# A change to a kernel

A Trainium2 kernel in Tile. Each change is traced through the code before it is run; then its result is given, and at the end why.

## The inputs

From the reference program:

~~~python
D_MODEL = 1024
BATCH = 1
SEQ = 256
DEPTH = 2
CHUNK = 64
N_A_LAYERS = DEPTH // 2
N_B_LAYERS = DEPTH - N_A_LAYERS
N_DENSE_FFN = (DEPTH + 1) // 2
N_MOE_FFN = DEPTH // 2
DEEPNORM_ALPHA = (2.0 * DEPTH) ** 0.25
DEEPNORM_BETA = (8.0 * DEPTH) ** -0.25
LN_EPS = 1e-5
RET_HEADS = 4
RET_QK_DIM = D_MODEL // RET_HEADS
RET_V_WIDTH = 2 * D_MODEL
RET_V_DIM = RET_V_WIDTH // RET_HEADS
RET_IN_WIDTH = 2 * D_MODEL + 2 * RET_V_WIDTH
ROPE_BASE = 10000.0
SB_HEADS = 16
SB_HEAD_DIM = D_MODEL // SB_HEADS
SB_QBLOCK = 128
D_FF = 2816
N_EXPERTS = 8
TOP_K = 2
D_EXPERT = 3584
D_MIX = D_MODEL
ATTN_WIDTH = D_MIX // 2
ATTN_HEAD_DIM = 64
ATTN_HEADS = ATTN_WIDTH // ATTN_HEAD_DIM
DILATED_PATTERNS = ((128, 1), (512, 4), (2048, 16))
ROPE_THETA = 10000.0
MLSTM_WIDTH = D_MIX - ATTN_WIDTH
MLSTM_HEADS = 4
MLSTM_HEAD_DIM = MLSTM_WIDTH // MLSTM_HEADS
MLSTM_CHUNK = 128
MLSTM_CONV = 5
PROJ_COLS = 3 * ATTN_WIDTH + 4 * MLSTM_WIDTH + 4 * MLSTM_HEADS
FFN_CONV = 3
def setup_inputs(seed=0):
    out = dict(first_inputs(seed))
    for name, value in second_inputs(seed + 1).items():
        if name != "x":
            out[name + "_2"] = value
    return out
def setup_inputs(seed=0):
    import zlib
    import numpy as np
    out = dict(_drawn_inputs(seed))
    spreads = {}
    factors = {'mlstm_conv_b_2': 2.986, 'mlstm_head_g_2': 2.669, 'ffn_post_g_2': 3.598}
    for name, (base, spread) in spreads.items():
        noise = np.random.default_rng([zlib.crc32(name.encode()), seed]).standard_normal(out[name].shape)
        drawn = base * np.exp(spread * noise) if base else spread * noise
        out[name] = __import__('jax').numpy.asarray(drawn.astype(out[name].dtype))
    for name, factor in factors.items():
        out[name] = (out[name] * factor).astype(out[name].dtype)
    return out
~~~

## The kernel

This version passes the check below. Parts that the changes do not touch are left out, as marked.

~~~python
import math
from contextlib import ExitStack
import numpy as np
import concourse.bass as bass
import concourse.tile as tile
from concourse import mybir
from concourse._compat import with_exitstack
F32 = mybir.dt.float32
F32R = mybir.dt.float32r
BF = mybir.dt.bfloat16
I32 = mybir.dt.int32
U32 = mybir.dt.uint32
AF = mybir.ActivationFunctionType
OP = mybir.AluOpType
PSUM = bass.MemoryType.PSUM
S, D = 256, 1024
KC = D // 128
ALPHA = 4.0 ** 0.25
LN_EPS = 1e-5
RMS_EPS = 1e-6
NEG = -1e30
RH = 4
FT = 22
# ... lines 24 to 29 stand in the diff
        self.pairs = pairs
        self.free = [(pool, "b%d" % i, len(units)) for i in range(count)]
        self.n_load = self.n_h = self.n_l = self.n_get = self.n_done = 0
        self.rt, self.ht, self.held = {}, {}, {}
    def widen(self, slots):
        self.free = slots + self.free
    def take(self, i, name, dt=F32R):
# ... lines 37 to 39 left out
        return s[0].tile([128, UNIT], dt, tag=s[1], name=name), s
    def spare(self, i):
        return sum(i < s[2] for s in self.free)
# ... lines 43 to 56 left out
    def split_h(self):
# ... lines 58 to 63 left out
        self.nc.scalar.activation(h, self.rt[i][0], AF.Copy)
# ... lines 65 to 93 left out
    def done(self):
        self.free += self.held.pop(self.n_done)
        self.n_done += 1
def bcast(ap, n):
    return bass.AP(tensor=ap.tensor, offset=ap.offset, ap=[[0, 128], [1, n]])
def tok(t):
    return slice(t * 128, t * 128 + 128)
def half(f):
    return slice(f * 512, f * 512 + 512)
class Net:
    PAIRS, BUFS = 5, 13
    def __init__(self, ctx, tc, a):
        self.ctx, self.tc, self.nc, self.a = ctx, tc, tc.nc, a
        def pool(name, bufs, **k):
            return ctx.enter_context(tc.tile_pool(name=name, bufs=bufs, **k))
        self.ring = pool("ring", 1)
        self.gl, self.xt, self.xT = pool("gl", 1), pool("xt", 1), pool("xT", 1)
        self.sm = pool("sm", 2)
        self.ps = pool("ps", 1, space=PSUM)
        ctx.enter_context(tc.manual_schedule())
    def prepare(self, units):
        self.W = Stream(self.nc, self.ring, self.PAIRS, self.BUFS, units)
    def psA(self):
        return self.ps.tile([128, 2, 512], F32, tag="A", name="pa", bufs=2)
    def psP(self, shape, dt=F32):
        return self.ps.tile(shape, dt, tag="P", name="pp", bufs=4)
    def small(self, n, tag):
        return self.sm.tile([128, n], F32, tag=tag, name=tag)
    def load(self, pool, ap, shape, name):
        t = pool.tile(shape, F32, tag=name, name=name)
        self.nc.gpsimd.dma_start(t, ap)
        return t
    def consts(self):
# ... lines 127 to 130 left out
        self.slot = self.load(gl, a["c_slot"], [128, 128], "slot")
# ... lines 132 to 135 left out
        wr = self.sm.tile([128, KC, E], F32, tag="z", name="wr")
        nc.gpsimd.dma_start(wr, a["moe_w_router"])
        self.wr = gl.tile([128, KC, 2 * E], F32R, name="wrs")
        nc.gpsimd.tensor_copy(self.wr[:, :, :E], wr)
        nc.gpsimd.tensor_tensor(self.wr[:, :, E:], wr, self.wr[:, :, :E].bitcast(F32), op=OP.subtract)
        self.fold = self.load(gl, a["c_fold"], [2 * E, E], "fold")
        self.rot2 = self.load(gl, a["c_rot2"], [128, 2, 2, 32], "rot2")
        self.eps_ln = gl.tile([128, 1], F32, name="eps_ln")
        nc.vector.memset(self.eps_ln, LN_EPS)
# ... lines 145 to 153 stand in the diff
    def mm3(self, out, pairs):
        n = len(pairs)
        for i, (w, x) in enumerate(pairs):
            self.nc.tensor.matmul(out, lhsT=w, rhs=x, start=(i == 0), stop=(i == n - 1))
    def get8(self):
        return [x.rearrange("p (k c) -> p k c", k=KC) for x in self.W.get()]
    def projA(self, between=None, apart=False):
        h, l = self.get8()
        ps = [self.psP([128, S]) for _ in range(2)] if apart else self.psP([128, 2, S])
        for c in range(2):
            if c and between:
                between(ps)
            s = tok(c)
            self.mm3(ps[c] if apart else ps[:, c, :], [p for k in range(KC) for p in (
# ... lines 168 to 173 stand in the diff
        self.mm3(ps[:, t, :], [p for k in range(KC) for p in (
            (self.xh[:, k, s], h[:, k, :]), (self.xh[:, k, s], l[:, k, :]), (self.xl[:, k, s], h[:, k, :]))])
    def projB(self):
        w = self.get8()
        ps = self.psP([128, 2, 256])
        for t in range(2):
            self.tokB(ps, w, t)
        self.W.done()
        return ps
    def out_unit(self, acc, w, yh, yl, u, t, first, last):
        h, l = (x.rearrange("p (k c) -> p k c", k=2) for x in w)
        s = tok(t)
        for kk in range(2):
            k = 2 * u + kk
            for i, (x, ww) in enumerate(((yh, h), (yh, l), (yl, h))):
                for f in range(2):
                    self.nc.tensor.matmul(acc[:, f, :], lhsT=x[:, k, s], rhs=ww[:, kk, half(f)],
                                          start=(first and kk == 0 and i == 0), stop=(last and kk == 1 and i == 2))
    def proj_out(self, yh, yl, n, joint):
        accs = [self.psA(), self.psA()]
        m = 4
        for u in range(n - m):
# ... lines 196 to 198 left out
            self.W.done()
            self.W.advance()
        self.tail(accs, [(yh, yl, u) for u in range(n - m, n)], n == m, joint)
    def tail(self, accs, items, first, joint, hooks=()):
        m = len(items)
        ws = [self.W.get() for _ in range(m)]
        for i, (yh, yl, u) in enumerate(items):
            if i < len(hooks):
                hooks[i]()
            self.out_unit(accs[0], ws[i], yh, yl, u, 0, first and i == 0, i == m - 1)
        self.W.advance()
        joint.stats(0, accs[0])
        accs[1] = accs[1] or self.psA()
        for i, (yh, yl, u) in enumerate(items):
            self.out_unit(accs[1], ws[i], yh, yl, u, 1, first and i == 0, i == m - 1)
            self.W.done()
# ... lines 215 to 220 left out
    def head(self, joint, table, n=4):
        ws, ps = [], []
        for i in range(n):
            if i == n - 1:
                joint.trans(1)
                self.nc.scalar.preload_act_table_set(table + "_and_others")
            ws.append(self.get8())
            ps.append(self.psP([128, 2, 256]))
            self.tokB(ps[i], ws[i], 0)
        self.W.advance()
        for i in range(n):
# ... lines 232 to 238 stand in the diff
            nc.scalar.activation(x, ps, AF.Copy)
            return x
        def flip(x):
            pt = self.psP([128, 2, S])
            for c in range(2):
                for t in range(2):
                    nc.tensor.transpose(pt[:, c, tok(t)], x[:, t, tok(c)], self.ident)
            return pt
        k = 0
        for ps in first:
            x = copied(ps)
            if last is not None:
                yield flip(last)
            last = x
            k += 1
        ps = self.projA()
# ... lines 255 to 261 stand in the diff
        r = self.small(n, tag)
        self.nc.vector.reciprocal(r, sd)
        return r
# ... lines 265 to 270 stand in the diff
        fh, fl = (x.rearrange("p k s -> p (k s)") for x in (self.xh, self.xl))
        for p in range(4):
            s = half(p)
            nc.sync.dma_start(xr[:, s], a["xT"][:, s])
            nc.sync.dma_start(t[:, s], W.units[0][:, s])
        for p in range(4):
            s = half(p)
            self.split(fh[:, s], fl[:, s], xr[:, s])
            self.split(h[:, s], l[:, s], t[:, s])
        W.ht[0] = (h, l)
        W.held[0] = [sh, sl]
        W.free += [sx, sw]
        W.n_load = W.n_h = W.n_l = 1
        W.fill()
        W.advance()
        self.x = self.xt.tile([128, 2, D], F32, name="x")
        nc.sync.dma_start(self.x, a["x"])
    def rotary(self, ps, out, cos, sin, scale, pool):
        nc = self.nc
        t1 = pool.tile([128, 2, S], F32, tag="wk", name="t1", bufs=2)
        t2 = pool.tile([128, 2, S], F32, tag="wk", name="t2", bufs=2)
        for t, cs in ((t1, cos), (t2, sin)):
            nc.vector.scalar_tensor_tensor(t, ps, scale, cs[:, None, :].to_broadcast([128, 2, S]),
                                           op0=OP.mult, op1=OP.mult)
        nc.gpsimd.tensor_tensor(out[:, 0, :], t1[:, 0, :], t2[:, 1, :], op=OP.subtract)
        nc.gpsimd.tensor_tensor(out[:, 1, :], t2[:, 0, :], t1[:, 1, :], op=OP.add)
    def retention(self):
        nc, tc, a = self.nc, self.tc, self.a
        W = self.W
        with tc.tile_pool(name="r1", bufs=1) as p, tc.tile_pool(name="r2", bufs=2) as w:
            cs = self.load(p, a["c_rot1"], [128, 2, S], "cs")
            ds = p.tile([128, 2, RH, 384], F32, tag="ds", name="ds")
            dec, sc = ds[:, 0], ds[:, 1]
            nc.gpsimd.dma_start(dec, a["c_decay"])
            qk = p.tile([128, 2, RH, 2, S], F32, tag="b0", name="qk")
            v = p.tile([128, 2, 2 * D], F32, tag="b1", name="v")
            onT = p.tile([128, 16, S], F32, tag="b2", name="onT")
            def scores(h):
                ps = self.psP([128, 384])
                for i in range(2):
                    nc.tensor.matmul(ps[:, :256], lhsT=qk[:, 1, h, i, :128], rhs=qk[:, 0, h, i, :],
                                     start=(i == 0), stop=(i == 1))
                for i in range(2):
                    nc.tensor.matmul(ps[:, 256:], lhsT=qk[:, 1, h, i, 128:], rhs=qk[:, 0, h, i, 128:],
                                     start=(i == 0), stop=(i == 1))
                nc.vector.tensor_tensor(sc[:, h, :], ps, dec[:, h, :], op=OP.mult)
            on = {}
            def pv(h, t):
                ps = self.psP([128, 512])
                vs = half(h)
                if t == 0:
                    nc.tensor.matmul(ps, lhsT=sc[:, h, :128], rhs=v[:, 0, vs], start=True, stop=True)
                else:
                    nc.tensor.matmul(ps, lhsT=sc[:, h, 128:256], rhs=v[:, 0, vs], start=True, stop=False)
                    nc.tensor.matmul(ps, lhsT=sc[:, h, 256:], rhs=v[:, 1, vs], start=False, stop=True)
                st = self.sm.tile([128, 6], F32, tag="st1", name="st1")
                nc.vector.bn_stats(st, ps)
                mv = self.small(2, "mv")
                nc.vector.bn_aggr(mv, st)
                r = self.rstd(mv[:, 1:2], self.eps_ln, 1.0)
                on[h, t] = w.tile([128, 512], F32, tag="wk", name="on")
                nc.vector.tensor_scalar(on[h, t], ps, mv[:, 0:1], r, op0=OP.subtract, op1=OP.mult)
            def tr(h, t):
                o = on.pop((h, t))
                ps = self.psP([128, 4, 128])
                for j in range(4):
                    nc.tensor.transpose(ps[:, j, :], o[:, tok(j)], self.ident)
# ... lines 338 to 344 stand in the diff
            todo = []
            for h in range(RH):
                for u in range(2):
                    ps = self.projB()
                    c = h * 512 + u * 256
                    nc.scalar.activation(v[:, :, c:c + 256], ps, AF.Copy)
                    for f in todo:
                        f()
                    todo = []
                    if u == 0:
                        scores(h)
                        if h > 0:
                            pv(h - 1, 0)
                            todo = [lambda h=h: (pv(h - 1, 1), tr(h - 1, 0))]
                    elif h > 0:
                        todo = [lambda h=h: tr(h - 1, 1)]
                    W.advance()
            pv(3, 0)
# ... lines 363 to 369 stand in the diff
                    nc.scalar.preload_act_table_set("silu_and_others")
                    joint = LayerNorm(self, p, w, 0, "ds")
                sg = w.tile([128, 2, S], F32, tag="wk", name="sg")
                nc.scalar.activation(sg, ps, AF.Silu)
                nc.vector.tensor_tensor(sg, sg, onT[:, 2 * j:2 * j + 2, :], op=OP.mult)
                self.split(yh[:, 2 * j:2 * j + 2, :], yl[:, 2 * j:2 * j + 2, :], sg)
                W.advance()
            self.proj_out(yh, yl, 8, joint)
            return joint
    def ffn(self, joint0):
        nc, tc, W = self.nc, self.tc, self.W
        with tc.tile_pool(name="f1", bufs=1) as p, tc.tile_pool(name="f2", bufs=2) as w:
# ... lines 382 to 388 stand in the diff
                self.split(yh[:, j, :], yl[:, j, :], sg)
                W.advance()
            self.proj_out(yh, yl, FT // 2, joint)
            return joint
    def stick(self, joint0):
        nc, tc, a, W = self.nc, self.tc, self.a, self.W
        self.span = ExitStack()
        inner = ExitStack()
        o = self.shared = self.span.enter_context(tc.tile_pool(name="s0", bufs=1))
# ... lines 398 to 400 left out
        p = inner.enter_context(tc.tile_pool(name="s1", bufs=1))
        w = inner.enter_context(tc.tile_pool(name="s2", bufs=2))
# ... lines 403 to 412 left out
        def z(c):
            A = self.psA()
            za[c] = A
            for j in range(2):
                r = slice(64 * j, 64 * j + 64)
                nc.tensor.matmul(A[:, j, :256], lhsT=kT[r, c, :128], rhs=qT[r, c, :], start=True, stop=True)
                nc.tensor.matmul(A[:, j, 256:384], lhsT=kT[r, c, 128:], rhs=qT[r, c, 128:], start=False, stop=True,
                                 skip_group_check=True)
            e = w.tile([128, 2, 384], F32, tag="e", name="e")
            nc.scalar.activation(e, A[:, :, :384], AF.Abs)
            nc.scalar.activation(e, e, AF.Exp, scale=-1.0)
            nc.scalar.activation(e, e, AF.Ln, bias=1.0)
            nc.vector.scalar_tensor_tensor(e, A[:, :, :384], 0.0, e, op0=OP.max, op1=OP.add)
            d = e.rearrange("p j (b t) -> p j b t", b=3)[:, :, 0::2, :]
            nc.gpsimd.tensor_tensor(d, d, mask[:, None, None, :].to_broadcast([128, 2, 2, 128]), op=OP.mult)
            spt[c] = e, [w.tile([128, 2, 384], F32R, tag=x, name=x, bufs=1) for x in ("sh", "sl")]
# ... lines 429 to 432 left out
        def between(c):
            A, sp = za.pop(c), spt.pop(c)
            def mm(o, l, r):
                nc.tensor.matmul(o, lhsT=l, rhs=r, start=False, stop=True, skip_group_check=True)
            for j in range(2):
                mm(A[:, j, :128], self.identb, negb)
                mm(A[:, j, 256:384], self.identb, negb)
            for x in sp:
                for j in range(2):
                    mm(A[:, j, :256], triN, x[:, j, :256])
                    mm(A[:, j, 128:256], oneN, x[:, j, 256:])
                    mm(A[:, j, 256:384], triN, x[:, j, 256:])
            wt[c] = w.tile([128, 2, 384], F32, tag="w", name="w")
            nc.scalar.activation(wt[c], A[:, :, :384], AF.Exp)
        def pv(c):
            x = wt.pop(c)
            ps = self.psP([128, S])
            for j in range(2):
                r = slice(64 * j, 64 * j + 64)
                hd = slice(c * 128 + 64 * j, c * 128 + 64 * j + 64)
                nc.tensor.matmul(ps[r, :], lhsT=v[:, 0, hd], rhs=x[:, j, :256], start=True, stop=False,
                                 skip_group_check=True)
                nc.tensor.matmul(ps[r, 128:], lhsT=v[:, 1, hd], rhs=x[:, j, 256:], start=False, stop=True,
                                 skip_group_check=True)
            self.split(oh[:, c, :], ol[:, c, :], ps)
        first = self.head(joint0, "natural_log_exp")
        for u in range(3):
            nc.scalar.activation(v[:, :, u * 256:u * 256 + 256], next(first), AF.Copy)
            W.advance()
        kx = w.tile([128, 2, 384], F32, tag="w", name="kx")[:, :, :256]
        nc.scalar.activation(kx, next(first), AF.Copy)
        for u in range(1, 8):
            W.advance()
            i = u // 2
            def query(ps, c):
                nc.scalar.activation(qT[:, 2 * i + c, :], ps[c], AF.Copy, scale=0.125)
            def first_block(ps):
                if u == 1:
                    pk = self.psP([128, 2, S])
                    for c in range(2):
                        for t in range(2):
                            nc.tensor.transpose(pk[:, c, tok(t)], kx[:, t, tok(c)], self.ident)
                    nc.scalar.activation(kT[:, :2, :], pk, AF.Copy)
                query(ps, 0)
            if u % 2:
                query(self.projA(first_block, True), 1)
            else:
                nc.scalar.activation(kT[:, 2 * i:2 * i + 2, :], self.projA(), AF.Copy)
# ... lines 481 to 484 left out
            if c > 1:
                pv(c - 2)
            if c > 0:
                between(c - 1)
        W.advance()
        wv, ps = self.get8(), self.psP([128, 2, 256])
# ... lines 491 to 493 left out
        pv(5)
        self.tokB(ps, wv, 1)
        W.done()
        nc.scalar.activation(v[:, :, 768:], ps, AF.Copy)
        between(6)
        parts(7)
        joint = LayerNorm(self, o, w, 2, "kT")
        def last():
            pv(6)
            pv(7)
# ... lines 504 to 506 left out
        self.tail([self.psA(), None], [(oh, ol, u) for u in range(4)], True, joint,
                  [lambda: None, lambda: between(7), last])
        return joint
    def open_moe(self):
        W = self.W
        self.mp = p = self.span.enter_context(self.tc.tile_pool(name="m1", bufs=1))
        self.moe_i = i = W.n_get
        end = i + 6 * E * SL
        W.widen([(p, "yy", i + 44), (p, "acc", i + 46), (p, "more", end)])
        W.fill()
    def moe(self, joint0):
        nc, tc, a, W = self.nc, self.tc, self.a, self.W
        with self.span:
            p, o = self.mp, self.shared
            end = self.moe_i + 6 * E * SL
# ... lines 522 to 524 left out
            def wide(name):
                return o.tile([128, 2, D], F32R, tag=name, name="x3" + name)
            X3[0] = wide("oh"), wide("ol")
# ... lines 528 to 540 left out
            def logits(t):
                ps = self.psP([2 * E, 128])
                self.mm3(ps, [(self.wr[:, k, :], x[:, k, tok(t)]) for k in range(KC) for x in (self.xh, self.xl)])
                nc.scalar.activation(lt[:, t, :], ps, AF.Copy)
                ps = self.psP([128, E])
                nc.tensor.matmul(ps, lhsT=lt[:, t, :], rhs=self.fold, start=True, stop=True)
                nc.scalar.activation(lg[:, t, :], ps, AF.Copy)
            def route(t):
# ... lines 549 to 553 left out
                nc.vector.tensor_tensor(sel[:, t, :], s1[:, 0, t, :], s1[:, 1, t, :], op=OP.add)
            def high_part(t):
                nc.scalar.activation(X3[0][0][:, t, :], x[:, t, :], AF.Copy)
            def low_part(t):
                h, l = X3[0]
                nc.vector.tensor_tensor(l[:, t, :], x[:, t, :], h[:, t, :].bitcast(F32), op=OP.subtract)
            logits(0)
            high_part(0)
            joint0.trans(1)
            route(0)
# ... lines 564 to 570 stand in the diff
            nc.vector.tensor_tensor(pw[:, :, 0:1], top[:, :, 1:2], top[:, :, 0:1], op=OP.subtract)
            nc.scalar.preload_act_table_set("exp_and_others")
            nc.scalar.activation(pw[:, :, 0:1], pw[:, :, 0:1], AF.Exp)
            nc.scalar.preload_act_table_set("silu_and_others")
            ps = self.psP([128, 3, E])
            nc.tensor.matmul(ps[:, 0, :], lhsT=low, rhs=sel[:, 0, :], start=True, stop=True)
# ... lines 577 to 580 left out
            nc.vector.scalar_tensor_tensor(posm, ps[:, :2, :], 1.0, sel, op0=OP.add, op1=OP.mult)
            nc.vector.tensor_scalar(posm, posm, -1.0, None, op0=OP.add)
            def onehot(dst, e, base):
                for t in range(2):
                    if base:
                        nc.vector.tensor_scalar(dst[:, t], slot, float(base), posm[:, t, e:e + 1],
                                                op0=OP.add, op1=OP.is_equal)
                    else:
                        nc.vector.tensor_scalar(dst[:, t], slot, posm[:, t, e:e + 1], None, op0=OP.is_equal)
            PM, XG = {}, {}
            def onehots(pr):
                PM[pr] = p.tile([128, 2, 2, 128], F32R, tag="PM", name="PM", bufs=2)
# ... lines 593 to 598 left out
            def gather(dh, dl, src, n, kk, wide=False):
                A = self.psA() if wide else None
                qs = [A[:, i, :].rearrange("p (j c) -> p j c", j=2) if wide else self.psP([128, 2, n])
                      for i in range(2)]
                for x, q in zip(X3[0], qs):
                    for j in range(2):
                        k = 2 * kk + j
                        for t in range(2):
                            nc.tensor.matmul(q[:, j, :], lhsT=x[:, t, tok(k)], rhs=src(t),
                                             start=(t == 0), stop=(t == 1))
                nc.scalar.activation(dh[:, 2 * kk:2 * kk + 2, :], qs[0], AF.Copy)
                nc.vector.tensor_copy(dl[:, 2 * kk:2 * kk + 2, :], qs[1])
            def regather(new=True):
                if new:
                    X3[0] = wide("oh"), wide("ol")
# ... lines 614 to 616 left out
            def gather_step(pr, kk, wide=False):
                if kk == 0:
                    XG[pr] = self.new_xT() if pr % 2 else (
                        o.tile([128, KC, S], F32R, tag="kT", name="xgh"),
                        p.tile([128, KC, S], F32R, tag="xgl", name="xgl"))
                gather(XG[pr][0], XG[pr][1], lambda t: PM[pr][:, t], 256, kk, wide)
                if kk == 3:
                    n = (2 * pr + 1 if pr < 3 else E) * 6 * SL
                    W.widen([(o, t, self.moe_i + n + (26, 26, 8, -14)[pr]) for t in ("oh", "ol")])
            def gates():
                nc.vector.tensor_scalar(pw[:, :, 1:2], pw[:, :, 0:1], 1.0, None, op0=OP.add)
                nc.vector.reciprocal(pw[:, :, 2:3], pw[:, :, 1:2])
                nc.vector.tensor_tensor(pw[:, :, 3:4], pw[:, :, 0:1], pw[:, :, 2:3], op=OP.mult)
                for t in range(2):
                    nc.vector.tensor_scalar(gate[:, t, :], s1[:, 0, t, :], pw[:, t, 2:3], None, op0=OP.mult)
                    nc.vector.scalar_tensor_tensor(gate[:, t, :], s1[:, 1, t, :], pw[:, t, 3:4], gate[:, t, :],
                                                   op0=OP.mult, op1=OP.add)
            def slot_gate(dst, src, e):
# ... lines 635 to 638 left out
                nc.scalar.activation(dst, q, AF.Copy)
            def back(dst, src):
# ... lines 641 to 643 left out
                nc.scalar.activation(dst, q, AF.Copy)
            def mm_in(q, xh, xl, h, l, k0, nk=4):
                h = h.rearrange("p (k c) -> p k c", k=nk)
                l = l.rearrange("p (k c) -> p k c", k=nk)
                for kk in range(nk):
                    k = k0 + kk
                    for i, (x, ww) in enumerate(((xh, h), (xh, l), (xl, h))):
                        nc.tensor.matmul(q, lhsT=x[:, k, :], rhs=ww[:, kk, :], start=(k == 0 and i == 0),
                                         stop=(k == KC - 1 and i == 2))
            def mm_out(A, hh, hl, h, l, s, k0, nk=2):
                h = h.rearrange("p (k c) -> p k c", k=nk)
                l = l.rearrange("p (k c) -> p k c", k=nk)
                for kk in range(nk):
                    k = k0 + kk
                    for i, (x, ww) in enumerate(((hh, h), (hh, l), (hl, h))):
# ... lines 659 to 662 left out
            def act(g, u, y):
                nc.scalar.activation(y, g, AF.Silu)
                nc.vector.tensor_tensor(y, y, u, op=OP.mult)
# ... lines 666 to 668 left out
            def turn(y, hh, hl):
                q = self.psP([128, 4, 128])
                for j in range(4):
                    nc.tensor.transpose(q[:, j, :], y[:, tok(j)], self.ident)
                self.split(hh, hl, q)
            def scaled(A, sg):
                yy = p.tile([128, 2, D], F32R, tag="yy", name="yy")
                yh, yl = yy[:, 0, :], yy[:, 1, :]
                for q, s in A:
                    nc.scalar.activation(yh[:, s], q, AF.Copy, scale=sg)
                    nc.vector.scalar_tensor_tensor(yl[:, s], q, sg, yh[:, s].bitcast(F32),
                                                   op0=OP.mult, op1=OP.subtract)
                return yh, yl
            def sums(n):
                A = [self.psA() for _ in range(n)]
# ... lines 684 to 686 left out
            def combine(P, yh, yl, t, wide, first=False):
                q = self.psA() if wide else None
                for f in range(2):
                    r = q[:, f, :] if wide else self.psP([128, 512])
                    for i, y in enumerate((yh, yl)):
                        nc.tensor.matmul(r, lhsT=P[:, t, :], rhs=y[:, half(f)], start=(i == 0), stop=(i == 1))
                    if not wide:
                        o = acc[:, t, half(f)]
                        nc.vector.tensor_tensor(o, r, o, op=OP.add)
                if wide:
                    o, q = acc[:, t, :], q.rearrange("p f c -> p (f c)")
                    if first:
                        nc.vector.tensor_copy(o, q)
                    else:
                        nc.vector.tensor_tensor(o, q, o, op=OP.add)
            def overflow():
# ... lines 703 to 705 left out
                gh, gl = (ov_x[:, i * D:i * D + D].rearrange("p (k s) -> p k s", k=KC) for i in range(2))
                P2 = p.tile([128, 2, 2, 128], F32R, tag="PM", name="P2", bufs=2)[:, :, 0]
# ... lines 708 to 714 left out
                X3[0] = wide("oh"), wide("ol")
                with tc.If(most > 128):
                    regather(False)
                    for e in range(E):
                        onehot(P2, e, 128)
                        back(T2, P2)
                        sg = sgate[:, E + e:E + e + 1]
                        ov_r = p.tile([128, UNIT], F32, tag="yy", name="ov_r")[:, :D]
                        slot_gate(sg, P2, e)
# ... lines 724 to 735 left out
                        yh, yl = scaled(A[1], sg)
# ... lines 737 to 740 left out
            for st in [(e, s) for e in range(E) for s in range(SL)] + [None]:
                if st is not None:
# ... lines 743 to 748 left out
                    xh, xl = (t[:, :, tok(e % 2)] for t in XG[e // 2])
                    g = self.psP([128, 512])
                    for hf in range(2):
# ... lines 752 to 754 left out
                        mm_in(g, xh, xl, *W.get(), 4 * hf)
                        W.done()
# ... lines 757 to 773 left out
                if st is not None:
                    u = self.psP([128, 512])
                    for hf in range(2):
                        mm_in(u, xh, xl, *W.get(), 4 * hf)
                        W.done()
# ... lines 779 to 784 left out
                    if e == E - 1 and 2 <= s < 6:
                        c = (slice(None), s // 4, half(s % 2))
                        nc.gpsimd.tensor_scalar(x[c], x[c], ALPHA, None, op0=OP.mult)
                        nc.gpsimd.tensor_tensor(acc[c], acc[c], x[c], op=OP.add)
# ... lines 789 to 822 left out
    def hybrid(self, l, joint0):
        nc, tc, a, W = self.nc, self.tc, self.a, self.W
        with tc.tile_pool(name="h1", bufs=1) as p, tc.tile_pool(name="h2", bufs=2) as w:
# ... lines 826 to 836 left out
            cs = self.rot2
            gs = p.tile([128, 2, KC, 100], F32R, tag="at", name="gs")
            gh, gl = gs[:, 0], gs[:, 1]
            negm = p.tile([128, 2, 128], BF, name="negm")
            qk = p.tile([128, 2, 4, S], F32, tag="qk", name="qk")
# ... lines 842 to 845 left out
            sg = p.tile([128, 2, 512], F32, tag="sg", name="sg")
# ... lines 847 to 885 left out
            at = p.tile([128, 4, 2, S], F32, tag="at", name="at")
            dn = {}
            def rotated(ps):
                x = w.tile([128, 2, 4, 2, 32], F32, tag="cv", name="ro")
                t1, t2 = (w.tile([128, 2, 8, 32], F32, tag="wk", name=n) for n in ("t1", "t2"))
# ... lines 891 to 893 left out
                t1, t2 = (t.rearrange("p t (h i) d -> p t h i d", i=2) for t in (t1, t2))
# ... lines 895 to 906 left out
            def attend(n):
# ... lines 908 to 919 left out
                if n > 0:
                    nc.scalar.activation(at[:, 2 + (n - 1) % 2], A[:, 0, :].rearrange("p (t s) -> p t s", t=2), AF.Copy)
# ... lines 922 to 925 left out
                for t in range(2):
                    nc.vector.tensor_tensor_reduce(x[:, t, :], ps[:, t, :], bias[:, t, :], 1.0, -3e38, op0=OP.add,
                                                   op1=OP.max, accum_out=m[:, t:t + 1])
                nm = self.small(2, "nm")
                nc.vector.tensor_scalar(nm, m, -1.0, None, op0=OP.mult)
# ... lines 931 to 933 left out
            def normalise(n):
# ... lines 935 to 937 left out
                nc.vector.tensor_tensor(x, x, d[:, :, None].to_broadcast([128, 2, S]), op=OP.mult)
            def pv(c):
                ps = self.psP([128, S])
                for j in range(2):
                    hd = slice((2 * c + j) * 64, (2 * c + j) * 64 + 64)
                    for jt in range(2):
                        nc.tensor.matmul(ps[64 * j:64 * j + 64, :], lhsT=v[:, jt, hd], rhs=at[:, 2 + j, jt, :],
                                         start=(jt == 0), stop=(jt == 1), skip_group_check=True)
                self.split(ya[0][:, c, :], ya[1][:, c, :], ps)
            Dt = {}
            def gates(h):
                A = self.psA()
                f, b = h, 32 + h
                def row(r, c0, c1):
                    q = slice(0, 4) if r < 32 else slice(32, 36)
                    return negid[q, r:r + 1].to_broadcast([4, 128]), M[q, c0:c1]
                def mm(o, lr, start):
                    nc.tensor.matmul(o, lhsT=lr[0], rhs=lr[1], start=start, stop=True, skip_group_check=True)
# ... lines 956 to 966 left out
            def mscores(h):
                ps = self.psP([128, 2, S])
                for t in range(2):
                    nc.tensor.matmul(ps[:, t, :], lhsT=mqk[:, 4 + h, tok(t)], rhs=mqk[:, h, :], start=True, stop=True)
                x = Dt[h]
                k = 0.25 * 128.0 ** -0.5
                for i, c0, c1, t, s0 in ((0, 0, 256, 0, 0), (0, 256, 384, 1, 128), (1, 0, 128, 0, 0),
                                         (1, 128, 384, 1, 0)):
                    nc.vector.scalar_tensor_tensor(x[:, i, c0:c1], ps[:, t, s0:s0 + c1 - c0], k, x[:, i, c0:c1],
                                                   op0=OP.mult, op1=OP.mult)
            ssq = p.tile([128, 8], F32, name="ssq")
            def mout(h):
# ... lines 979 to 998 left out
                for t in range(2):
                    y = mix[:, t, tok(h)]
                    nc.vector.tensor_scalar(y, o(0, t)[:, :128], r[:, 0, t:t + 1], None, op0=OP.mult)
                    nc.vector.scalar_tensor_tensor(y, o(1, t)[:, :128], r[:, 1, t:t + 1], y, op0=OP.mult, op1=OP.add)
                    j = w.tile([128, 128], BF, tag="junk1", name="junk1")
                    nc.scalar.activation(j, y, AF.Square, accum_out=ssq[:, 2 * h + t:2 * h + t + 1])
            def conv(ps, i, u):
                y = w.tile([128, 2, S], F32, tag="cv", name="cv")
                ks = [cw[:, 4 * i + 2 * u + c, :] for c in range(2)]
                for c, k in enumerate(ks):
                    nc.scalar.activation(y[:, c, :], ps[:, c, :], AF.Identity, scale=k[:, 2:3], bias=k[:, 5:6])
                return ps, y, ks, mqk[:, 4 * i + 2 * u:4 * i + 2 * u + 2, :]
            def taps(ps, y, ks, dst):
                for j, (o, s) in ((0, (slice(2, S), slice(0, S - 2))), (1, (slice(1, S), slice(0, S - 1))),
                                  (3, (slice(0, S - 1), slice(1, S))), (4, (slice(0, S - 2), slice(2, S)))):
                    for c, k in enumerate(ks):
                        nc.vector.scalar_tensor_tensor(y[:, c, o], ps[:, c, s], k[:, j:j + 1], y[:, c, o],
                                                       op0=OP.mult, op1=OP.add)
                th = w.tile([128, 2, S], F32, tag="wk", name="th")
                nc.scalar.activation(th, y, AF.Tanh, scale=0.5)
                return dst, th, y
            def silu(dst, th, y):
                nc.vector.scalar_tensor_tensor(dst, th, 1.0, y, op0=OP.add, op1=OP.mult)
# ... lines 1022 to 1024 left out
            def mnorm():
                nc.scalar.preload_act_table_set("sqrt_and_others")
                nc.scalar.activation(rs, ssq, AF.Sqrt, scale=4.0 / 128, bias=eps4)
                nc.vector.reciprocal(rs, rs)
            def gated(i, ps):
                c = slice(256 * i, 256 * i + 256)
                nc.scalar.activation(sg[:, :, c], ps, AF.Tanh, scale=0.5)
                nc.vector.scalar_tensor_tensor(sg[:, :, c], sg[:, :, c], 1.0,
                                               hg[:, None, c].to_broadcast([128, 2, 256]), op0=OP.add, op1=OP.mult)
            def mfinal(i):
                for h in (2 * i, 2 * i + 1):
                    for t in range(2):
                        y = mix[:, t, tok(h)]
                        nc.vector.scalar_tensor_tensor(y, y, rs[:, 2 * h + t:2 * h + t + 1], sg[:, t, tok(h)],
                                                       op0=OP.mult, op1=OP.mult)
            first = self.head(joint0, "natural_log_exp")
# ... lines 1041 to 1044 left out
            for u in range(14):
                A = u in (5, 6, 9, 10)
                ps = next(first) if u < 4 else self.projA() if A else self.projB()
                if 0 < u < 5:
                    i = u - 1
                    flip([qk[:, i % 2, i // 2 * 2:i // 2 * 2 + 2]], aq.pop(i), 0, 1.0 if i % 2 else 0.125)
# ... lines 1051 to 1055 left out
                elif u in (4, 8):
                    i = u // 8
                    nc.scalar.activation(v[:, :, i * 256:i * 256 + 256], ps, AF.Copy)
                elif u in (7, 11):
                    i = u // 11
                    nc.scalar.activation(va[:, :, 2 * i:2 * i + 2, :128], ps.rearrange("p t (h d) -> p t h d", h=2),
                                         AF.Copy)
                else:
                    gated(u - 12, ps)
                if u in (7, 9, 11, 13):
                    pv((u - 7) // 2)
# ... lines 1067 to 1074 left out
                if A:
                    silu(*c)
# ... lines 1077 to 1087 left out
            ym = [p.tile([128, 4, S], F32R, tag=x, name="ym") for x in ("va", "qk")]
            def normed(i):
                flip([y[:, 2 * i:2 * i + 2, :] for y in ym], mix, 2 * i)
            self.tail([self.psA(), self.psA()], [(*ya, 0), (*ya, 1), (*ym, 0), (*ym, 1)], True, joint,
                      [lambda: mfinal(1), lambda: normed(0), lambda: normed(1)])
            return joint
    def conv_ffn(self, l, joint0):
        nc, tc, a, W = self.nc, self.tc, self.a, self.W
        with tc.tile_pool(name="c1", bufs=1) as p, tc.tile_pool(name="c2", bufs=2) as w:
            joint = RmsNorm(self, p, w, a["ffn_post_g"][l], a["mix_pre_g"][1] if l == 0 else None)
            cw = self.load(p, a["conv3"][l], [128, 2 * FT, 4], "cw")
            yh = p.tile([128, FT, S], F32R, name="yh")
            yl = p.tile([128, FT, S], F32R, name="yl")
            for j, ps in enumerate(self.features(self.head(joint0, "gelu_apprx_tanh"), FT, w)):
                u = w.tile([128, 2, S], F32, tag="u", name="u")
                for c in range(2):
                    k = cw[:, j + c * FT, :]
                    nc.scalar.activation(u[:, c, :], ps[:, c, :], AF.Identity, scale=k[:, 1:2], bias=k[:, 3:4])
                for c in range(2):
                    k = cw[:, j + c * FT, :]
                    nc.vector.scalar_tensor_tensor(u[:, c, 1:], ps[:, c, :S - 1], k[:, 0:1], u[:, c, 1:],
                                                   op0=OP.mult, op1=OP.add)
                    nc.vector.scalar_tensor_tensor(u[:, c, :S - 1], ps[:, c, 1:], k[:, 2:3], u[:, c, :S - 1],
                                                   op0=OP.mult, op1=OP.add)
                more = W.split_h()
                nc.scalar.activation(u[:, 0, :], u[:, 0, :], AF.Gelu_apprx_tanh)
                nc.vector.tensor_tensor(u[:, 0, :], u[:, 0, :], u[:, 1, :], op=OP.mult)
# ... lines 1115 to 1118 left out
            self.proj_out(yh, yl, FT // 2, joint)
            return joint
class Joint:
    early = (0, 1, 2)
    def __init__(self, net, p, w):
        self.n, self.nc, self.p, self.w = net, net.nc, p, w
    def gains(self, tag, *aps):
        t = self.p.tile([128, 2, D], F32, tag=tag, name="gains")
        for i, ap in enumerate(aps):
            self.nc.gpsimd.dma_start(t[:, i, :], bcast(ap, D))
        return t[:, 0, :], t[:, 1, :]
    def begin(self):
        n = self.n
        self.xo = self.xn = n.x
        self.nc.scalar.preload_act_table_set("sqrt_and_others")
        self.src = {}
    def trans(self, t):
# ... lines 1136 to 1141 stand in the diff
            for j in range(4):
                nc.tensor.transpose(q[:, j, :], src[:, tok(4 * f + j)], n.ident)
            k = slice(4 * f, 4 * f + 4)
            n.split(n.xh[:, k, tok(t)], n.xl[:, k, tok(t)], q)
    def flat(self, acc):
        return acc if len(acc.shape) == 2 else acc.rearrange("p a b -> p (a b)")
class LayerNorm(Joint):
    def __init__(self, net, p, w, i, tag="jg"):
        super().__init__(net, p, w)
        self.g, self.b = self.gains(tag, net.a["ln_g"][i], net.a["ln_b"][i])
    def norm(self, z, dst, t):
# ... lines 1153 to 1158 left out
        for f in range(2):
            s = half(f)
            nc.vector.scalar_tensor_tensor(z[:, s], z[:, s], mv[:, 0:1], self.g[:, s], op0=OP.subtract, op1=OP.mult)
            if f == 0:
                nc.vector.reciprocal(r, sd)
            nc.vector.scalar_tensor_tensor(dst[:, s], z[:, s], r, self.b[:, s], op0=OP.mult, op1=OP.add)
    def stats(self, t, acc):
# ... lines 1166 to 1171 left out
        for f in range(2):
            s = half(f)
            nc.vector.scalar_tensor_tensor(z[:, s], self.xo[:, t, s], ALPHA, acc[:, s], op0=OP.mult, op1=OP.add)
# ... lines 1175 to 1177 left out
class PreNorm:
    def pre(self, t):
# ... lines 1180 to 1182 left out
        junk = n.sm.tile([128, D], BF, tag="junk", name="junk", bufs=1)
        for f in range(2):
            nc.scalar.activation(junk[:, half(f)], x[:, half(f)], AF.Square, accum_out=ss[:, f:f + 1])
        nc.vector.tensor_tensor(ss[:, 2:3], ss[:, 0:1], ss[:, 1:2], op=OP.add)
        r = n.rstd(ss[:, 2:3], n.eps_rms, 1.0 / D)
        z = n.sm.tile([128, D], F32, tag="z", name="z")
        for f in range(2):
            s = half(f)
            nc.vector.scalar_tensor_tensor(z[:, s], x[:, s], r, self.g2[:, s], op0=OP.mult, op1=OP.mult)
        self.src[t] = z
class MoeNorm(LayerNorm, PreNorm):
    def __init__(self, net, p, w, i, pre):
        Joint.__init__(self, net, p, w)
        g = p.tile([128, 2, D], F32, tag="oh", name="jg")
        b = p.tile([128, 2, D], F32, tag="ol", name="jb")
        self.g, self.g2, self.b = g[:, 0, :], g[:, 1, :], b[:, 0, :]
        for t, ap in ((self.g, net.a["ln_g"][i]), (self.b, net.a["ln_b"][i]), (self.g2, net.a["mix_pre_g"][pre])):
            net.nc.gpsimd.dma_start(t, bcast(ap, D))
# ... lines 1201 to 1209 left out
class RmsNorm(Joint, PreNorm):
    def __init__(self, net, p, w, post, pre, tag="jg"):
        super().__init__(net, p, w)
        if pre is None:
            self.g, self.g2 = self.gains(tag, post)[0], None
        else:
            self.g, self.g2 = self.gains(tag, post, pre)
    def stats(self, t, acc):
# ... lines 1218 to 1223 left out
        junk = n.sm.tile([128, D], BF, tag="junk", name="junk", bufs=1)
        nc.scalar.activation(junk, acc, AF.Square, accum_out=ss)
        for f in range(2):
            nc.vector.tensor_tensor(z[:, half(f)], acc[:, half(f)], self.g[:, half(f)], op=OP.mult)
        r = n.rstd(ss, n.eps_rms, 1.0 / D)
        for f in range(2):
            s = half(f)
            nc.vector.scalar_tensor_tensor(self.xn[:, t, s], z[:, s], r, self.xo[:, t, s], op0=OP.mult, op1=OP.add)
            if self.g2 is None:
                nc.sync.dma_start(n.a["out"][tok(t), s], self.xn[:, t, s])
# ... lines 1234 to 1238 left out
def unit_list(a):
    def flat(ap):
        return [ap[i] for i in range(ap.shape[0])]
# ... lines 1242 to 1274 left out
def constants():
# ... lines 1276 to 1281 left out
    c["c_rot1"] = np.stack([np.cos(ang), np.sin(ang)], 1).astype(f)
    inv = (f(10000.0) ** (-np.arange(0, 64, 2, dtype=f) / f(64))).astype(f)
    ang = (np.arange(S, dtype=f)[:, None] * inv[None, :]).astype(f)
    c["c_rot2"] = np.stack([np.cos(ang), np.sin(ang)], 1).astype(f).reshape(2, 128, 2, 32).transpose(1, 0, 2, 3)
# ... lines 1286 to 1306 left out
def layout(i):
    con = np.ascontiguousarray
    def cols(w, order=None):
        n = w.shape[1] // 128
        w = w.reshape(KC, 128, n, 128)
        if order is not None:
            w = w[:, :, order]
        return con(w.reshape(KC, 128, n // 2, 256).transpose(2, 1, 0, 3)).reshape(n // 2, 128, UNIT)
    def rows(w):
        return con(w.reshape(-1, 2, 128, D).transpose(0, 2, 1, 3)).reshape(-1, 128, UNIT)
    inter = np.arange(2 * FT).reshape(2, FT).T.reshape(-1)
# ... lines 1318 to 1320 left out
    o["xT"] = con(x.reshape(S, KC, 128).transpose(2, 1, 0)).reshape(128, UNIT)
# ... lines 1322 to 1328 left out
    o["moe_w_router"] = con(i["moe_w_router"][0].reshape(KC, 128, E).transpose(1, 0, 2))
    w = i["moe_w_in"][0].reshape(E, 2, 4, 128, 2, SL, 512)
    o["moe_w_in"] = con(w.transpose(0, 5, 4, 1, 3, 2, 6)).reshape(E, SL, 2, 2, 128, UNIT)
    w = i["moe_w_out"][0].reshape(E, SL, 2, 2, 128, D)
    o["moe_w_out"] = con(w.transpose(0, 1, 2, 4, 3, 5)).reshape(E, SL, 2, 128, UNIT)
# ... lines 1334 to 1343 left out
    o["w_gate"] = np.zeros((2, 128, KC, 100), wi.dtype)
    o["w_gate"][..., rows_] = wi[:, :, 3584:].reshape(2, KC, 128, 16).transpose(0, 2, 1, 3)
# ... lines 1346 to 1353 left out
    o["conv3"] = con(c3.reshape(2, 4, 2 * FT, 128).transpose(0, 3, 2, 1))
# ... lines 1355 to 1370 left out
~~~

## The check

Each version is built for the chip and then run in the instruction-level simulator with its race detector on. The run must end, and the outputs must be finite and agree with the reference within bounds. A version can fail by a data race, a semaphore race, a deadlock, NaN or inf, wrong values, a read of memory that it has not written, or a refusal by the build. The simulator fills memory that was never written with NaN and refuses most reads of bytes that still belong to an earlier tile. Tile gives a tile its slot at its first write; tiles of one tag take their slots in the order in which the code first writes them, while other ready work may be reordered; a deadlock over slots is found when the kernel is built.

## Change 1, to the kernel above

~~~diff
--- before.py
+++ after.py
@@ -24,6 +24,11 @@
 E = 8
 SL = 7
 UNIT = 2048
+class Lent:
+    def __init__(self, ap):
+        self.ap = ap
+    def tile(self, shape, dt, tag, name):
+        return self.ap if dt == F32 else self.ap.bitcast(dt)
 class Stream:
     def __init__(self, nc, pool, pairs, count, units):
         self.nc, self.units = nc, units
@@ -145,9 +150,8 @@
         self.eps_rms = gl.tile([128, 1], F32, name="eps_rms")
         nc.vector.memset(self.eps_rms, RMS_EPS)
     def new_xT(self):
-        xh = self.xT.tile([128, KC, S], F32R, tag="xh", name="xh")
-        xl = self.xT.tile([128, KC, S], F32R, tag="xl", name="xl")
-        return xh, xl
+        self.xx = x = self.xT.tile([128, 2, KC, S], F32R, tag="x", name="xx")
+        return x[:, 0], x[:, 1]
     def split(self, h, l, src, eng=None):
         self.nc.scalar.activation(h, src, AF.Copy)
         (eng or self.nc.vector).tensor_tensor(l, src, h.bitcast(F32), op=OP.subtract)
@@ -168,6 +172,22 @@
                 (h[:, k, s], self.xh[:, k, :]), (h[:, k, s], self.xl[:, k, :]), (l[:, k, s], self.xh[:, k, :]))])
         self.W.done()
         return ps
+    def projW(self, pool, tag, between=None):
+        h, l = self.get8()
+        A = self.psA()
+        x = pool.tile([128, 2, S], F32, tag=tag, name="sum", bufs=2)
+        for c in range(2):
+            if c and between:
+                between()
+            s, o = tok(c), A[:, c, :].rearrange("p (j s) -> p j s", j=2)
+            for k in range(KC):
+                self.nc.tensor.matmul(o, lhsT=h[:, k, s], rhs=self.xp[:, :, k, :], start=(k == 0), stop=False)
+                self.nc.tensor.matmul(o[:, 0, :], lhsT=l[:, k, s], rhs=self.xh[:, k, :], start=False,
+                                      stop=(k == KC - 1), skip_group_check=True)
+            self.nc.scalar.activation(x[:, c, :], o[:, 1, :], AF.Copy)
+            self.nc.vector.tensor_tensor(x[:, c, :], o[:, 0, :], x[:, c, :], op=OP.add)
+        self.W.done()
+        return x
     def tokB(self, ps, w, t):
         h, l = w
         s = tok(t)
@@ -232,7 +252,7 @@
             self.tokB(ps[i], ws[i], 1)
             self.W.done()
             yield ps[i]
-    def features(self, first, n, pool):
+    def features(self, first, n, pool, wide=False):
         nc, last = self.nc, None
         def copied(ps):
             x = pool.tile([128, 2, 256], F32, tag="fl", name="fl", bufs=2)
@@ -255,7 +275,7 @@
         yield flip(last)
         yield ps
         for _ in range(n - k - 1):
-            yield self.projA()
+            yield self.projW(pool, "fl") if wide else self.projA()
     def rstd(self, var, eps, scale, n=1, tag="rs"):
         sd = self.small(n, tag + "_sd")
         self.nc.scalar.activation(sd, var, AF.Sqrt, bias=eps, scale=scale)
@@ -265,6 +285,7 @@
     def start(self):
         nc, a = self.nc, self.a
         self.xh, self.xl = self.new_xT()
+        self.xp = self.xx
         W = self.W
         (xr, sx), (t, sw) = W.take(0, "xr", F32), W.take(0, "raw", F32)
         (h, sh), (l, sl) = W.take(0, "wh"), W.take(0, "wl")
@@ -338,7 +359,7 @@
                 nc.scalar.activation(onT[:, 4 * h:4 * h + 4, tok(t)], ps, AF.Copy)
             for i in range(2):
                 for h in range(RH):
-                    ps = self.projA()
+                    ps = self.projA() if i == h == 0 else self.projW(w, "wk")
                     self.rotary(ps, qk[:, i, h], cs[:, 0, :], cs[:, 1, :], 1.0, w)
                     W.advance()
             nc.scalar.preload_act_table_set("sqrt_and_others")
@@ -363,7 +384,7 @@
             yh = p.tile([128, 16, S], F32R, tag="b0", name="yh")
             yl = p.tile([128, 16, S], F32R, tag="b1", name="yl")
             for j in range(8):
-                ps = self.projA(lambda ps: (tr(2, 1), pv(3, 1)) if j == 0 else None)
+                sg = self.projW(w, "wk", lambda: (tr(2, 1), pv(3, 1)) if j == 0 else None)
                 if j < 2:
                     tr(3, j)
                 if j == 0:
@@ -382,7 +403,7 @@
             joint = LayerNorm(self, p, w, 1)
             yh = p.tile([128, FT, S], F32R, name="yh")
             yl = p.tile([128, FT, S], F32R, name="yl")
-            for j, ps in enumerate(self.features(self.head(joint0, "silu"), FT, w)):
+            for j, ps in enumerate(self.features(self.head(joint0, "silu"), FT, w, True)):
                 sg = w.tile([128, S], F32, tag="sg", name="sg")
                 nc.scalar.activation(sg, ps[:, 0, :], AF.Silu)
                 nc.vector.tensor_tensor(sg, sg, ps[:, 1, :], op=OP.mult)
@@ -564,7 +585,8 @@
             low_part(0)
             logits(1)
             high_part(1)
-            W.widen([(self.xT, x, self.moe_i + 70) for x in ("xh", "xl")])
+            lent = self.xT.tile([128, 2, UNIT], F32, tag="x", name="lent")
+            W.widen([(Lent(lent[:, i, :]), None, self.moe_i + 70) for i in range(2)])
             W.pairs = 3
             W.fill()
             route(1)
@@ -1136,6 +1158,7 @@
         n, nc = self.n, self.nc
         if t == 0:
             n.xh, n.xl = n.new_xT()
+            n.xp = n.xx
         src = self.src[t]
         for f in range(2):
             q = n.psA()[:, 0, :].rearrange("p (b c) -> p b c", b=4) if t else n.psP([128, 4, 128])
~~~

### Trace

1. Hunks in order.
- `Lent` wraps a fixed access pattern behind a `tile()` method.
- `new_xT` makes one tile [128, 2, KC, S], tag "x", in pool xT, and records `self.xx`.
- `projW` is new: one psA tile (two PSUM banks), plus an SBUF tile `x` from the caller's pool and tag, bufs=2. It returns that SBUF tile.
- `features` gains `wide`, which uses `projW(pool, "fl")`.
- `start` and `trans` set `xp`.
- The retention q/k loop uses `projW(w, "wk")` for all but the first unit.
- The retention gate loop binds `sg = self.projW(w, "wk", ...)` in place of `ps = ...`.
- `ffn` passes True for `wide`.
- `moe` makes tile `lent` and widens the stream with two `Lent` halves.

2. `new_xT` and space. The old pair took 2 × 8 × 256 × 4 = 16384 bytes per partition. The new tile takes 2 × 8 × 256 × 4 = 16384. Tile `lent` is 2 × 2048 × 4 = 16384 under the same tag. Pool xT, opened with bufs=1, does not grow.

3. Is `xp` bound before its first use? `start` sets `self.xp = self.xx` right after its `new_xT()`, and `trans(0)` does the same. `gather_step` also calls `new_xT()`, which moves `xx`, but only `xp` is read by `projW`, so the expert tiles cannot leak into it. The halves `x[:, 0]` and `x[:, 1]` are the `xh` and `xl` that `split` fills. This closes.

4. `projW` operands. `o = A[:, c, :]` viewed as [128, 2, 256] is 512 fp32, one bank. The moving operand `self.xp[:, :, k, :]` is [128, 2, 256], 512 columns, within the limit. The stationary `h[:, k, s]` is 128 × 128, F32R on both sides. Sums: half 0 of the bank gets h·xh + l·xh, half 1 gets h·xl; their sum is the same three products as `projA`.

Accumulation flags: at k=0 the wide matmul has `start` True over the whole bank, setting the bits on all 512 columns. The l·xh matmul has start=False, so it adds. From k=1 on, both add. The Trainium skill's PSUM page says `last_mm` has no observable effect, so half 1 never being written with stop=True changes no value on the chip; whether the group check objects is not printed.

5. `projW` evacuation. ScalarE copies `o[:, 1, :]` to `x[:, c, :]`; then VectorE reads `o[:, 0, :]` and `x[:, c, :]`. VectorE has one PSUM input and one SBUF input, which is legal. It depends on the ScalarE write of `x`, so the two never read the bank together. TensorE meanwhile works on bank c=1. No collision.

6. Retention q/k loop, slots of tag "wk". Pool `w` is `tc.tile_pool(name="r2", bufs=2)`, and `projW` asks for `tag=tag, name="sum", bufs=2` with tag "wk". The consumer is `self.rotary(ps, qk[:, i, h], cs[:, 0, :], cs[:, 1, :], 1.0, w)`, whose own lines are
`t1 = pool.tile([128, 2, S], F32, tag="wk", name="t1", bufs=2)` and
`t2 = pool.tile([128, 2, S], F32, tag="wk", name="t2", bufs=2)`.
The pool is the same `w`, the tag the same, and there are two slots.

First trip, i=0, h=0: `projA` returns PSUM. t1 takes slot 0, t2 takes slot 1, both freed after the two gpsimd ops. Fine.

Second trip, i=0, h=1: `projW`'s `x` is first written by the ScalarE copy and takes a slot, say 0, once t1 of the first trip is released. `rotary` writes t1 from `ps`, which is `x`: t1 takes slot 1. Then `scalar_tensor_tensor(t2, ps, scale, ...)` is t2's first write and needs a slot.

7. Can either slot come free before that write? Slot 0 holds `x`, and its release depends on all its accessors; the last accessor is this very instruction, which reads `ps` = `x` to make t2. Slot 1 holds t1, whose last readers are `out[:, 0, :] = t1[:, 0, :] - t2[:, 1, :]` and `out[:, 1, :] = t2[:, 0, :] + t1[:, 1, :]`, and both need t2. So t2's write waits on a release that waits on t2's write, through either slot. Reordering cannot help: x must be written before t1 and t2, both read it, and the tag's tiles are first written in code order. The cycle is closed on every schedule.

8. Might another bufs value widen the tag? Every printed use of "wk" in `r2` (`t1`, `t2`, `on`, `sg`, `sum`) has bufs=2, explicitly or by the pool's default. Three tiles must live at once and there are two slots. The passing code kept the projection in PSUM and needed only t1 and t2.

9. Retention gate loop. The diff binds `sg`, but the lines after it, untouched, are `sg = w.tile([128, 2, S], F32, tag="wk", name="sg")` and `nc.scalar.activation(sg, ps, AF.Silu)`. In this function's scope `ps` was last bound by `ps = self.projB()` in the v loop, at h=3, u=1; the bindings inside `scores`, `pv` and `tr` are local. Unless an unprinted line intervenes (none is marked left out between those lines), the Silu takes the last v projection for all eight j and discards the gate sums. That would give finite wrong values, and would keep one P slot held through the loop.

The lambda's arity: `projW` calls `between()` without arguments, and the new lambda takes none. It matches.

10. `features` with `wide`. `projW(pool, "fl")` shares two slots with `copied`; by then `flip(last)` has been traced for the last copied tile. The consumer in `ffn` reads only `ps` into `sg`, tag "sg", so at most two "fl" tiles are live. No cycle there.

11. `moe`: `take` calls `s[0].tile([128, UNIT], dt, tag=s[1], name=name)`, which fits `Lent.tile`'s parameters. `lent` waits for the release of `xx` after `logits(1)`, as the pair did before. Successive units in one half are ordered by access tracking on the one tile. The limit `moe_i + 70` is unchanged. Nothing fails there on the printed lines.

12. Weighing. Two faults were found: the three-tiles-in-two-slots cycle of tag "wk" in `rotary`, certain on every schedule and met when the build allocates slots; and the stale `ps` in the gate loop, which would show only once the kernel ran and its output was compared. The build meets the first one first, so the forecast is a deadlock over slots at i=0, h=1 of the retention q/k loop.

Verdict before the run: it deadlocks (chance of passing: 2 in 100).

### Result

The version deadlocked.

~~~text
DeadlockException: Deadlock detected!
Tile raw_281 (needed by I-282, InstDMACopy from kernel.py::56) is waiting for a slot of tag 'b9' of pool 'ring' (bufs=1); all of that tag's slots are held by raw_114.
Tile t2_272 (needed by I-274, InstTensorScalarPtr from kernel.py::314) is waiting for a slot of tag 'wk' of pool 'r2' (bufs=2); all of that tag's slots are held by sum_234, t1_271.
If the tiles on a line above must be live at the same time, raise bufs= for their tag or give some of them another tag.
  line 1390, in kernel: with tile.TileContext(nc) as tc:
~~~

## Why change 1 failed

Another version passed the same check. Against the failing version (the hunks that bear on the fault; one other is left out):

~~~diff
--- before.py
+++ after.py
@@ -306,13 +305,12 @@
         W.advance()
         self.x = self.xt.tile([128, 2, D], F32, name="x")
         nc.sync.dma_start(self.x, a["x"])
-    def rotary(self, ps, out, cos, sin, scale, pool):
+    def rotary(self, ps, out, cos, sin, pool, own):
         nc = self.nc
-        t1 = pool.tile([128, 2, S], F32, tag="wk", name="t1", bufs=2)
+        t1 = pool.tile([128, 2, S], F32, tag="wk", name="t1", bufs=2) if own else ps
         t2 = pool.tile([128, 2, S], F32, tag="wk", name="t2", bufs=2)
-        for t, cs in ((t1, cos), (t2, sin)):
-            nc.vector.scalar_tensor_tensor(t, ps, scale, cs[:, None, :].to_broadcast([128, 2, S]),
-                                           op0=OP.mult, op1=OP.mult)
+        for t, cs in ((t2, sin), (t1, cos)):
+            nc.vector.tensor_tensor(t, ps, cs[:, None, :].to_broadcast([128, 2, S]), op=OP.mult)
         nc.gpsimd.tensor_tensor(out[:, 0, :], t1[:, 0, :], t2[:, 1, :], op=OP.subtract)
         nc.gpsimd.tensor_tensor(out[:, 1, :], t2[:, 0, :], t1[:, 1, :], op=OP.add)
     def retention(self):
@@ -359,8 +357,9 @@
                 nc.scalar.activation(onT[:, 4 * h:4 * h + 4, tok(t)], ps, AF.Copy)
             for i in range(2):
                 for h in range(RH):
-                    ps = self.projA() if i == h == 0 else self.projW(w, "wk")
-                    self.rotary(ps, qk[:, i, h], cs[:, 0, :], cs[:, 1, :], 1.0, w)
+                    first = i == h == 0
+                    ps = self.projA() if first else self.projW(w, "wk")
+                    self.rotary(ps, qk[:, i, h], cs[:, 0, :], cs[:, 1, :], w, first)
                     W.advance()
             nc.scalar.preload_act_table_set("sqrt_and_others")
             todo = []
@@ -384,13 +383,16 @@
             yh = p.tile([128, 16, S], F32R, tag="b0", name="yh")
             yl = p.tile([128, 16, S], F32R, tag="b1", name="yl")
             for j in range(8):
-                sg = self.projW(w, "wk", lambda: (tr(2, 1), pv(3, 1)) if j == 0 else None)
                 if j < 2:
+                    ps = self.projA(lambda ps: (tr(2, 1), pv(3, 1)) if j == 0 else None)
                     tr(3, j)
                 if j == 0:
                     nc.scalar.preload_act_table_set("silu_and_others")
                     joint = LayerNorm(self, p, w, 0, "ds")
-                sg = w.tile([128, 2, S], F32, tag="wk", name="sg")
+                if j < 2:
+                    sg = w.tile([128, 2, S], F32, tag="wk", name="sg")
+                else:
+                    sg = ps = self.projW(w, "wk")
                 nc.scalar.activation(sg, ps, AF.Silu)
                 nc.vector.tensor_tensor(sg, sg, onT[:, 2 * j:2 * j + 2, :], op=OP.mult)
                 self.split(yh[:, 2 * j:2 * j + 2, :], yl[:, 2 * j:2 * j + 2, :], sg)
~~~

The message names the pair: `t2_272` waits for a slot of tag 'wk' of pool 'r2' (bufs=2), and `sum_234` and `t1_271` hold both.

The change made the input of `rotary` a tile of that tag: `ps = self.projA() if i == h == 0 else self.projW(w, "wk")`. From the second trip (`i=0`, `h=1`), "sum" takes one slot and `t1`, written first in `for t, cs in ((t1, cos), (t2, sin))`, takes the other. The write of `t2` still reads "sum", so "sum" cannot be released. `t1` is read last by the two gpsimd operations, which need `t2`. Three tiles must live together in two slots. The deciding rule, that a slot is freed only after its tile's last access, comes from the language description and the message.

In the kernel before the change, `ps` was a PSUM tile, so only `t1` and `t2` used the tag in that loop.

The line about `raw_281`, waiting on ring tag 'b9' held by `raw_114`, is likely a consequence: the weight stream stops behind the same stall.

The repair writes `t2` first and sets `t1 = ... if own else ps`, so the cosine product overwrites "sum" in place. Two tiles then suffice. `own` is true only for the first trip, whose input is in PSUM. This cures the cycle.

On a chip. The build stops while the instructions are being ordered, so no program exists and nothing reaches a chip.

The trace in hindsight. The forecast was right, and by the real cause. Steps 6 and 7 decided it: three live tiles, two slots, and the message names exactly those holders.

One false aside, in step 3: "only `xp` is read by `projW`". `projW` also reads `rhs=self.xh[:, k, :]`; the step's conclusion does not depend on it.

Step 9's second fault, the stale `ps` in the gate loop, stands in the code but was not run. The passing version does not have it: it binds `ps` on both branches, by `projA` for `j < 2` and by `sg = ps = self.projW(w, "wk")` otherwise.

Step 4's open question about the group check on `stop` is not settled by this result.

To carry over. When a projection's result moves from PSUM into an SBUF tag that its consumer also allocates from, count the input together with the consumer's temporaries at the last read of the input, and compare with that tag's bufs.
